# Moving the low-half weight split of the first down-projection unit of each MLP from GpSimd to VectorE

A Trainium2 kernel in raw Bass, reviewed for correctness before it was run.

## The reference

~~~python
import jax, jax.numpy as jnp
from jax import lax
import numpy as np
D_MODEL = 1024
BATCH = 1
SEQ = 512
DEPTH = 2
DEC_BATCH = 8
DEC_SEQ = 4
PAST_LEN = 4096
PAGE_SIZE = 128
N_MIXERS = 2
N_A = (DEPTH + 1) // 2
N_B = DEPTH // 2
H_A = 8
DV_A = D_MODEL // H_A
DK_A = DV_A // 2
CHUNK_A = 64
IN_A = 2 * H_A * DK_A + 2 * D_MODEL + 2 * H_A
CONV_W = 3
D_FF = 4 * D_MODEL
N_MOD = 6
EPS = 1e-6
kernel_name = "mlstm_shortconv_hybrid_step"
def rmsnorm(x, g):
    xf = x.astype(jnp.float32)
    y = xf * lax.rsqrt(jnp.mean(xf * xf, axis=-1, keepdims=True) + EPS)
    return y.astype(x.dtype) * g
def modulate(x, g, shift, scale):
    return rmsnorm(x, g) * (1 + scale[:, None, :]) + shift[:, None, :]
def mlstm_chunk(carry, xs):
    C0, n0, m0 = carry
    q, k, v, ig, lf = xs
    L = q.shape[2]
    b = jnp.cumsum(lf, axis=-1)
    causal = jnp.tril(jnp.ones((L, L), dtype=bool))
    dmat = jnp.where(causal, b[..., :, None] - b[..., None, :] + ig[..., None, :], -jnp.inf)
    inter = b + m0[..., None]
    m = jnp.maximum(inter, jnp.max(dmat, axis=-1))
    s = jnp.einsum('bhtd,bhsd->bhts', q, k) * jnp.exp(dmat - m[..., None])
    e_inter = jnp.exp(inter - m)
    num = jnp.einsum('bhts,bhse->bhte', s, v) + e_inter[..., None] * jnp.einsum('bhtd,bhde->bhte', q, C0)
    den = jnp.sum(s, axis=-1) + e_inter * jnp.einsum('bhtd,bhd->bht', q, n0)
    h = num / jnp.maximum(jnp.abs(den), jnp.exp(-m))[..., None]
    m_l = m[..., -1]
    a = jnp.exp(b[..., -1:] - b + ig - m_l[..., None])
    decay = jnp.exp(b[..., -1] + m0 - m_l)
    C1 = decay[..., None, None] * C0 + jnp.einsum('bhs,bhsd,bhse->bhde', a, k, v)
    n1 = decay[..., None] * n0 + jnp.einsum('bhs,bhsd->bhd', a, k)
    return (C1, n1, m_l), h
def mlstm_mixer(h, C0, n0, m0, w_in, b_gates, g_head, w_out):
    bn, t, _ = h.shape
    hk = H_A * DK_A
    p = (h @ w_in).astype(jnp.float32)
    q = p[..., :hk]
    k = p[..., hk:2 * hk] * (DK_A ** -0.5)
    v = p[..., 2 * hk:2 * hk + D_MODEL]
    o = p[..., 2 * hk + D_MODEL:2 * hk + 2 * D_MODEL]
    gates = p[..., 2 * hk + 2 * D_MODEL:] + b_gates.astype(jnp.float32)
    ig = gates[..., :H_A]
    lf = jax.nn.log_sigmoid(gates[..., H_A:])
    L = CHUNK_A if t % CHUNK_A == 0 else t
    nc = t // L
    def heads(z, d):
        return z.reshape(bn, t, H_A, d).transpose(0, 2, 1, 3)
    def chunks(z):
        return jnp.moveaxis(z.reshape(bn, H_A, nc, L, *z.shape[3:]), 2, 0)
    xs = (chunks(heads(q, DK_A)), chunks(heads(k, DK_A)), chunks(heads(v, DV_A)),
          chunks(ig.transpose(0, 2, 1)), chunks(lf.transpose(0, 2, 1)))
    init = (C0.astype(jnp.float32), n0.astype(jnp.float32), m0.astype(jnp.float32))
    (C1, n1, m1), hs = lax.scan(mlstm_chunk, init, xs)
    hs = jnp.moveaxis(hs, 0, 2).reshape(bn, H_A, t, DV_A)
    hs = hs * lax.rsqrt(jnp.mean(hs * hs, axis=-1, keepdims=True) + EPS)
    hs = hs.transpose(0, 2, 1, 3).reshape(bn, t, D_MODEL)
    y = (hs * g_head.astype(jnp.float32) * jax.nn.sigmoid(o)).astype(h.dtype)
    return y @ w_out, C1.astype(h.dtype), n1.astype(h.dtype), m1.astype(h.dtype)
def conv_mixer(h, buf, w_in, w_conv, w_out):
    t = h.shape[1]
    p = h @ w_in
    bg = p[..., :D_MODEL]
    cg = p[..., D_MODEL:2 * D_MODEL]
    xt = p[..., 2 * D_MODEL:]
    u = cg * xt
    full = jnp.concatenate([buf.astype(u.dtype), u], axis=1)
    y = w_conv[0] * full[:, 0:t]
    for j in range(1, CONV_W):
        y = y + w_conv[j] * full[:, j:j + t]
    return (bg * y) @ w_out, full[:, t:]
def trunk(x, c, C0s, n0s, m0s, bufs, ada_w, ada_b, norm_g, final_norm_g,
          mlstm_w_in, mlstm_b_gates, mlstm_head_g, mlstm_w_out,
          conv_w_in, conv_w, conv_w_out, mlp_w_up, mlp_w_down):
    new_C, new_n, new_m, new_buf = [], [], [], []
    for i in range(DEPTH):
        mod = (jax.nn.silu(c) @ ada_w[i] + ada_b[i]).reshape(c.shape[0], N_MOD, D_MODEL)
        hn = modulate(x, norm_g[i, 0], mod[:, 0], mod[:, 1])
        j = i // N_MIXERS
        if i % N_MIXERS == 0:
            out, C1, n1, m1 = mlstm_mixer(hn, C0s[j], n0s[j], m0s[j], mlstm_w_in[j],
                                          mlstm_b_gates[j], mlstm_head_g[j], mlstm_w_out[j])
            new_C.append(C1)
            new_n.append(n1)
            new_m.append(m1)
        else:
            out, b1 = conv_mixer(hn, bufs[j], conv_w_in[j], conv_w[j], conv_w_out[j])
            new_buf.append(b1)
        x = x + mod[:, 2][:, None, :] * out
        hn = modulate(x, norm_g[i, 1], mod[:, 3], mod[:, 4])
        f = jnp.square(jax.nn.relu(hn @ mlp_w_up[i])) @ mlp_w_down[i]
        x = x + mod[:, 5][:, None, :] * f
    return (rmsnorm(x, final_norm_g), jnp.stack(new_C), jnp.stack(new_n),
            jnp.stack(new_m), jnp.stack(new_buf))
def setup_inputs(seed: int = 0) -> dict:
    key = jax.random.key(seed)
    ks = jax.random.split(key, 24)
    def nrm(k, shape, s):
        return jax.random.normal(k, shape, jnp.float32) * s
    d = D_MODEL
    return {
        "x_prompt": nrm(ks[0], (BATCH, SEQ, d), 1.0),
        "x_sample": nrm(ks[1], (DEC_BATCH, DEC_SEQ, d), 1.0),
        "c_prompt": nrm(ks[2], (BATCH, d), 1.0),
        "c_sample": nrm(ks[3], (DEC_BATCH, d), 1.0),
        "state_mlstm_C": nrm(ks[4], (N_A, DEC_BATCH, H_A, DK_A, DV_A), DK_A ** -0.5),
        "state_mlstm_n": nrm(ks[5], (N_A, DEC_BATCH, H_A, DK_A), DK_A ** -0.5),
        "state_mlstm_m": nrm(ks[6], (N_A, DEC_BATCH, H_A), 1.0),
        "state_conv": nrm(ks[7], (N_B, DEC_BATCH, CONV_W - 1, d), 1.0),
        "ada_w": nrm(ks[8], (DEPTH, d, N_MOD * d), d ** -0.5),
        "ada_b": nrm(ks[9], (DEPTH, N_MOD * d), 0.02),
        "norm_g": 1.0 + nrm(ks[10], (DEPTH, 2, d), 0.02),
        "final_norm_g": 1.0 + nrm(ks[11], (d,), 0.02),
        "mlstm_w_in": nrm(ks[12], (N_A, d, IN_A), d ** -0.5),
        "mlstm_b_gates": jnp.concatenate([nrm(ks[13], (N_A, H_A), 0.1),
                                          3.0 + nrm(ks[14], (N_A, H_A), 0.1)], axis=-1),
        "mlstm_head_g": 1.0 + nrm(ks[15], (N_A, d), 0.02),
        "mlstm_w_out": nrm(ks[16], (N_A, d, d), d ** -0.5),
        "conv_w_in": nrm(ks[17], (N_B, d, 3 * d), d ** -0.5),
        "conv_w": nrm(ks[18], (N_B, CONV_W, d), CONV_W ** -0.5),
        "conv_w_out": nrm(ks[19], (N_B, d, d), d ** -0.5),
        "mlp_w_up": nrm(ks[20], (DEPTH, d, D_FF), d ** -0.5),
        "mlp_w_down": nrm(ks[21], (DEPTH, D_FF, d), D_FF ** -0.5),
    }
def reference(x_prompt, x_sample, c_prompt, c_sample, state_mlstm_C, state_mlstm_n,
              state_mlstm_m, state_conv, ada_w, ada_b, norm_g, final_norm_g,
              mlstm_w_in, mlstm_b_gates, mlstm_head_g, mlstm_w_out,
              conv_w_in, conv_w, conv_w_out, mlp_w_up, mlp_w_down):
    dt = x_prompt.dtype
    bp = x_prompt.shape[0]
    zC = jnp.zeros((N_A, bp, H_A, DK_A, DV_A), dt)
    zn = jnp.zeros((N_A, bp, H_A, DK_A), dt)
    zm = jnp.zeros((N_A, bp, H_A), dt)
    zb = jnp.zeros((N_B, bp, CONV_W - 1, D_MODEL), dt)
    y_prompt, prompt_C, prompt_n, prompt_m, prompt_conv = trunk(
        x_prompt, c_prompt, zC, zn, zm, zb, ada_w, ada_b, norm_g, final_norm_g,
        mlstm_w_in, mlstm_b_gates, mlstm_head_g, mlstm_w_out,
        conv_w_in, conv_w, conv_w_out, mlp_w_up, mlp_w_down)
    y_sample, sample_C, sample_n, sample_m, sample_conv = trunk(
        x_sample, c_sample, state_mlstm_C, state_mlstm_n, state_mlstm_m, state_conv,
        ada_w, ada_b, norm_g, final_norm_g,
        mlstm_w_in, mlstm_b_gates, mlstm_head_g, mlstm_w_out,
        conv_w_in, conv_w, conv_w_out, mlp_w_up, mlp_w_down)
    return (y_prompt, y_sample, prompt_C, prompt_n, prompt_m, prompt_conv,
            sample_C, sample_n, sample_m, sample_conv)
_drawn_inputs = setup_inputs
def setup_inputs(seed=0):
    import zlib
    import numpy as np
    out = dict(_drawn_inputs(seed))
    spreads = {}
    factors = {'final_norm_g': 2.752, 'mlstm_head_g': 6.181}
    for name, (base, spread) in spreads.items():
        noise = np.random.default_rng([zlib.crc32(name.encode()), seed]).standard_normal(out[name].shape)
        drawn = base * np.exp(spread * noise) if base else spread * noise
        out[name] = __import__('jax').numpy.asarray(drawn.astype(out[name].dtype))
    for name, factor in factors.items():
        out[name] = (out[name] * factor).astype(out[name].dtype)
    return out
~~~

## The kernel before

This version passed the check below.

Parts that the change does not touch are left out, as marked.

~~~python
import concourse.bass as bass
from concourse import mybir
from contextlib import ExitStack
F32 = mybir.dt.float32
F32R = mybir.dt.float32r
ALU = mybir.AluOpType
ACT = mybir.ActivationFunctionType
AX = mybir.AxisListType
P = 128
D = 1024
KT = D // P
SEQ, SB, ST = 512, 8, 4
PH, SH = SEQ // 2, SB * ST // 2
HALF = PH + SH
TOK = 2 * HALF
NS = SB * ST
NSEQ = 1 + SB
H, DK, DV = 8, 64, 128
DVA = DV + 1
NJ = SEQ // P
EPS = 1e-6
UPD = 6
UPD_AT = ((2, 2), (3, 1), (3, 6), (4, 3), (5, 1), (5, 6))
OG_LATE = 6
SSQ = 5
SLOTS, RAWS, ADAS, LEAD = 4, 2, 2, 3
NMOD = 6
DFF = 4 * D
QUARTERS = DFF // D
CONVW = 3
UROW = 2 + SEQ + SB * (2 + ST)
HALF_D = D // 2
XH = HALF + SB // 2 + 2
FIRST_STATS, FIRST_SPREAD, FIRST = (2, 1), (4, 1), 3
LAST_COL = HALF + PH - 1
T_QK, T_V, T_O, T_WOUT, T_MLP0, T_MLP0L, T_MLP0_LAST = 0, 8, 16, 24, 32, 48, 80
T_CG, T_XT, T_BG, T_COUT, T_MLP1, T_MLP1_LAST, T_END = 96, 104, 112, 120, 128, 176, 192
G_QK, G_V, G_O, G_WOUT, G_MLP0, G_MLP0L, G_MLP0_LAST = 0, 8, 16, 24, 32, 48, 80
G_CG, G_XT, G_BG, G_COUT, G_MLP1, G_MLP1_LAST = 96, 104, 112, 120, 128, 176
ADA_AFTER = {1: 0, 3: 1, 5: 2, 6: 3}
ADA_AFTER_O = {2: 0, 4: 1, 5: 2, 6: 3}
ADA_AFTER_W = {1: 0, 3: 1, 4: 2, 5: 3}
ADA_ORDER = (0, 1, 2, 4, 3, *range(5, 2 * NMOD))
ADA_RING = 16
BATCH = 5
GROUPS, GW, QW = 4, 32, 512
ADA_END = 2 * NMOD * KT
X_NORM0, X_Y, X_NORM1, X_NORM2, X_NORM3 = 0, 8, 16, 24, 32
FAST = (T_MLP0L, T_MLP0L + 16, T_MLP0_LAST, T_MLP1 + 16, T_MLP1 + 32, T_MLP1_LAST)
FAST0 = 3
T_RAW4 = T_MLP0L
SQUARE_AT = {3: (0,), 4: (1, 2), 5: (3,), 6: (4,), 7: (5, 6)}
RING = BATCH + 1
PAIRS, NP, GROUPS4 = 4, 7, 4
GROUP_LAST = (0, 2, 4, 6)
BANKS = ((0, 1, 2), (1, 3, 0), (3, 2, 1), (2, 0, 3))
HALF_FIRST = (0, 4, 1, 5, 2, 6, 3, 7)
SUMS_NEXT, SUMS_HI, SUMS_LOW = {0: 1, 2: 2, 3: 3}, {0: 0, 2: 1, 4: 2, 5: 3}, {0: 0, 1: 1, 3: 2, 4: 3}
def fast_of(t):
    for v, u in enumerate(FAST):
        if u <= t < u + KT:
            return v, u
    return None
def done(n):
    return n - KT * sum(u + KT <= n for u in FAST)
class Count:
    def __init__(self, engine, sem):
        self.engine, self.sem, self.n = engine, sem, 0
    def link(self, ins):
        ins.then_inc(self.sem, 1)
        self.n += 1
        self.engine.wait_ge(self.sem, self.n)
def halves(ap):
    return ap.rearrange("p (h c) -> p h c", h=2)
def prompt(ap):
    return halves(ap)[:, :, 0:PH]
def sample(ap):
    return halves(ap)[:, :, PH:HALF]
def sample4(ap):
    return sample(ap).rearrange("p h (b t) -> p h b t", t=ST)
def col(t):
    return (t // PH) * HALF + t % PH
def build_program(nc, ins, outs):
    ctx = ExitStack()
    with ctx:
        base = (nc.sbuf_base + 63) // 64 * 64
        mark = {"at": base}
# ... lines 88 to 100 left out
        def sem(name):
            return ctx.enter_context(nc.semaphore(name))
        ROW = TOK * 4
        at_x = region(KT * ROW)
        xT = sb("xT", [P, KT, TOK], at=at_x)
        NUMB = 2080
# ... lines 107 to 137 left out
        raw4 = sb("raw4", [P, 4, KT, P], at=mark["at"] - 4 * D * 4)
        at_w = region(2 * SLOTS * D * 4)
        wh = sb("wh", [P, SLOTS, KT, P], F32R, at=at_w)
        wl = sb("wl", [P, SLOTS, KT, P], F32R, at=at_w + SLOTS * D * 4)
        early0 = sb("early0", [P, 8, 2, QW], at=at_w)
        modT = sb("modT", [P, 2 * NMOD, KT, NSEQ])
# ... lines 144 to 216 left out
        OWN = {FIRST - 1: acc, FIRST: own[0], FIRST + 1: own[1]}
        XP = (None, XP1, XP2, XP2)
        XN = (None, (Yh, Yl), (Xh, Xl), (Xh, Xl))
        bcol = stat[:, 0, 0:FIRST]
        T_AT = (at_X, at_f)
# ... lines 222 to 232 left out
        G = ctx.enter_context(nc.psum_tensor("G", [P, 4, 512], F32))
        B = ctx.enter_context(nc.psum_tensor("B", [P, 4, 512], F32))
        B4, B5, B7, B6 = [B[:, i, :] for i in range(4)]
        rstd = B[:, 1:3, 0:HALF]
        SUMS = 500
# ... lines 238 to 246 left out
        xspill = nc.dram_tensor("xspill", [P, KT * TOK], F32, kind="Internal").ap()
        edec = nc.dram_tensor("edec", [H, SEQ - P], F32, kind="Internal").ap()
        negm = nc.dram_tensor("negm", [H, SEQ], F32, kind="Internal").ap()
# ... lines 250 to 254 left out
        s_au = sem("ada_tile_used")
        s_hi = sem("hi_ready")
        s_lo = sem("lo_ready")
        s_used = sem("tile_used")
        s_ev = sem("evacuated")
# ... lines 260 to 292 left out
        s_sd, s_sp = sem("sample_decay"), sem("sample_vector")
        s_ssc, s_spv, s_sht = sem("sample_scores"), sem("sample_numerators"), sem("sample_turned")
        s_srs = sem("sample_rs")
        s_kam, s_cu, s_upd, s_cud = sem("kam_ready"), sem("state_product"), sem("state_updated"), sem("all_state_updated")
        s_oldout = sem("sample_numerators_out")
        s_ssq = sem("head_squares_summed")
        s_selr = sem("selector")
        s_nm, s_row = sem("negM_rows_out"), [sem(f"negM_spread{i}") for i in range(2)]
        s_s, s_d, s_sel, s_pr = sem("scores"), sem("decay"), sem("masked"), sem("probs_ready")
        s_pv, s_num, s_sq, s_rs, s_hs = sem("pv"), sem("num_out"), sem("squares"), sem("head_rs"), sem("hs_ready")
        s_ht = sem("hs_turned")
        s_out = sem("stored")
        s_crin, s_crt, s_cre = sem("conv_rows_in"), sem("conv_rows_turned"), sem("conv_rows_out")
        s_ul, s_ult, s_ulo = sem("u_last"), sem("u_last_turned"), sem("u_last_out")
        s_fy, s_ft, s_fo = sem("final_gained"), sem("final_turned"), sem("final_first_half_out")
        s_fsa, s_fsv = sem("final_scaled_scalar"), sem("final_scaled_vector")
        s_raw4 = [sem(f"raw4_in{i}") for i in range(4)]
        s_ws, s_whi, s_wlo = sem("weight_sums"), sem("fast_hi"), sem("fast_lo")
        s_pu, s_part, s_cadd = sem("product_done"), sem("part_out"), sem("parts_added")
        s_c21, s_hsq, s_hfl = sem("c21_out"), sem("h_squared"), sem("h_low")
        s_tf, s_thi, s_tlo = sem("x_sums"), sem("x_sums_hi"), sem("x_sums_lo")
        s_usq = sem("first_squared")
        s_gn, s_xph, s_xp, s_xps, s_sc = sem("gain_ready"), sem("raw_x_high"), sem("raw_x"), sem("raw_x_samples"), sem("first_tiles_scaled")
        ctx.enter_context(nc.allow_non_contiguous_dma(reason="a few small loads of single elements"))
        block = ctx.enter_context(nc.Block())
        def at(n, j, per):
            return done(n) if j is None else j * per + n
        def split_wait(eng, t, j, per):
            eng.wait_ge(s_hi, at(t + 1, j, per))
            eng.wait_ge(s_lo, at(t + 1, j, per))
        def raw_wait(eng, t):
            if t < T_RAW4:
                eng.wait_ge(s_raw[t % RAWS], 16 * (t // RAWS + 1))
            else:
                eng.wait_ge(s_raw4[t % 4], 16 * ((t - T_RAW4) // 4 + 1))
        def raw_of(t):
            return raw[:, t % RAWS] if t < T_RAW4 else raw4[:, t % 4]
        def raw_used(eng, t, j=None, per=0):
            if t in (T_RAW4 + 2, T_RAW4 + 3):
                eng.wait_ge(s_au, BATCH * KT)
                return
            before = t - (RAWS if t < T_RAW4 + 4 else 4)
            if before < 0:
                return
            fast = fast_of(before)
            if fast is None:
                eng.wait_ge(s_lo, at(before + 1, j, per))
            else:
                v, u = fast
                eng.wait_ge(s_wlo, GROUPS4 * (PAIRS * v + (before - u) // 2 + 1))
        wh8, wl8 = [w[:, :, :, :].rearrange("p s (h k) c -> p (s h) (k c)", h=2) for w in (wh, wl)]
        def weights_in(u, p, i):
            b = 2 * (p % 2)
            if i == 0:
                return raw4[:, b:b + 1, 0:4, :].rearrange("p x k c -> p x (k c)"), 0, 1
            if i == 3:
                return raw4[:, b:b + 2, 4:8, :].rearrange("p x k c -> p x (k c)"), 5, 7
            return wsum[:, 2 * i - 2:2 * i, :], 2 * i - 1, 2 * i + 1
        def ada_fetch(queue, a):
            n, quad, k = ADA_ORDER[a // KT], a // 4 % 2, 2 * (a % 4)
            src = ins["ada_w"][n // NMOD].rearrange("(k p) n -> p k n", p=P)
            c = n % NMOD * D + QW * quad
            queue.dma_start(ada_tile(a), src[:, k:k + 2, c:c + QW])\
                .then_inc(s_ada2[a % ADAS] if a >= RING * KT else s_bat if a >= BATCH * KT else s_ada[a % ADAS] if a >= ADA_RING else s_early[a], 16)
        @block.sync
        def _(sp):
            def fetch(t, w, c, j=None, per=0):
                raw_used(sp, t, j, per)
                nc.sync.dma_start(raw_of(t), w.rearrange("(k p) n -> p k n", p=P)[:, :, bass.ds(c, P)])\
                    .then_inc(s_raw[t % RAWS] if t < T_RAW4 else s_raw4[t % 4], 16)
            def unit(t0, w, c0, j=None, per=0, order=range(KT)):
                if t0 in FAST:
                    for i, m in enumerate(HALF_FIRST):
                        fetch(t0 + i, w, c0 + P * m)
                    return
                for m in order:
                    fetch(t0 + m, w, c0 + P * m, j, per)
            w_in, w_out = ins["mlstm_w_in"][0], ins["mlstm_w_out"][0]
            nc.sync.dma_start(crow[0:1, :], ins["c_prompt"]).then_inc(s_cin, 16)
# ... lines 372 to 407 left out
            for a in range(H // 2):
                fetch(T_MLP0 + a, up[0], a * P)
                if a < H // 2 - 1:
                    sp.wait_ge(s_upd, SB * (a + 1))
                else:
                    sp.wait_ge(s_cud, 1)
                nc.sync.dma_start(state_rows(outs[6][0], a), C0[:, :, a, 0:DV]).then_inc(s_out, 16)
            unit(T_MLP0, up[0], 0, order=range(4, KT))
            unit(T_MLP0 + 8, down_rows(0, 0), 0)
            sp.wait_ge(s_nout, 1)
            nc.sync.dma_start(outs[7][0].rearrange("b (a h) d -> (b a) (h d)", h=2), nrow[0:SB * H // 2, :]).then_inc(s_out, 16)
# ... lines 419 to 429 left out
            for q in range(QUARTERS - 1):
                unit(T_MLP1 + 16 * q, up[1], q * D + D)
                unit(T_MLP1 + 16 * q + 8, down_rows(1, q + 1), 0)
            unit(T_MLP1_LAST, up[1], 0)
            unit(T_MLP1_LAST + 8, down_rows(1, 0), 0)
# ... lines 435 to 445 left out
        def _(act):
            chain = Count(act, s_a)
            def hi(t, j=None, per=0):
                if t >= T_END:
                    return
# ... lines 451 to 457 left out
                elif t >= SLOTS:
                    act.wait_ge(s_used, at(t - SLOTS + 1, j, per))
                else:
                    act.wait_ge(s_au, 8)
                nc.scalar.activation(wh[:, t % SLOTS], raw_of(t), ACT.Copy).then_inc(s_hi, 1)
            def hi_group(u, p, i):
                v = FAST.index(u)
# ... lines 465 to 472 left out
                else:
                    act.wait_ge(s_used, done(u - SLOTS + i + 1))
                src, b0, b1 = weights_in(u, p, i)
                nc.scalar.activation(wh8[:, b0:b1, :], src, ACT.Copy).then_inc(s_whi, 1)
# ... lines 477 to 578 left out
            def batch_next(n, i):
                act.wait_ge(s_used, done(T_MLP0 + FIRST))
                for a in range(KT * n + 2 * i, KT * n + 2 * i + 2):
                    ada_fetch(nc.scalar, a)
# ... lines 583 to 796 left out
            for m in range(KT):
                if m >= 1:
                    decays(m - 1)
                hi(T_V + m + LEAD)
                if m >= 3:
                    turned_out(m - 3)
# ... lines 803 to 813 left out
            for m in range(KT):
                if m == 0:
                    decays(H - 1)
                hi(T_O + m + LEAD)
                if m <= 1:
                    turned_out(H - 3 + m)
# ... lines 820 to 830 left out
            mixed(T_WOUT, G_WOUT, 4, None, ada_after=ADA_AFTER_W, raws=1)
            first_unit(1, T_MLP0, G_MLP0, 0, 1, first_relu, to_own(ACT.Relu), ada=5, squares=0)
            unit(T_MLP0 + 8, G_MLP0 + 8, None, sums=0, ada=6)
            for q in range(QUARTERS - 2):
                fast_up(T_MLP0L + 16 * q, 7 + 2 * q)
# ... lines 836 to 848 left out
            act.wait_ge(s_ult, 1)
            for i, bank in enumerate((B4, B6)):
                last = nc.scalar.activation(urows[:, i * 512:(i + 1) * 512], bank[0:2 * NSEQ, :], ACT.Copy)
            last.then_inc(s_ulo, 1)
# ... lines 853 to 856 left out
            for q in range(QUARTERS - 1):
                if q == 0:
                    first_unit(3, T_MLP1, G_MLP1, 1, 1, first_relu, to_own(ACT.Relu), squares=1)
                else:
                    fast_up(T_MLP1 + 16 * q)
                unit(T_MLP1 + 16 * q + 8, G_MLP1 + 16 * q + 8, None, sums=1 if q == 0 else None)
            fast_up(T_MLP1_LAST)
            unit(T_MLP1_LAST + 8, G_MLP1_LAST + 8, None)
            act.wait_ge(s_ft, 1)
            for j, bank in enumerate((B4, B5, B6, B7)):
                last = nc.scalar.activation(yrow[:, j, 0:HALF_D], bank, ACT.Copy)
            last.then_inc(s_fo, 1)
            act.wait_ge(s_rms, 5)
            act.wait_ge(s_ft, 3)
            act.wait_ge(s_fo, 1)
            for j in range(2):
                scale = rms[:, 1, j:j + 1]
                nc.scalar.activation(yrow[:, j, HALF_D:], G[:, j, :], ACT.Identity, scale=scale)
                nc.scalar.activation(yrow[:, j, 0:HALF_D], yrow[:, j, 0:HALF_D], ACT.Identity, scale=scale).then_inc(s_fsa, 1)
        @block.gpsimd
        def _(pool):
            chain = Count(pool, s_p)
            def lo(t, j=None, per=0):
                if t >= T_END or fast_of(t) is not None:
                    return
                pool.wait_ge(s_hi, at(t + 1, j, per))
                nc.gpsimd.tensor_tensor(wl[:, t % SLOTS], raw_of(t), wh[:, t % SLOTS].bitcast(F32),
                                        ALU.subtract).then_inc(s_lo, 1)
            def lows(t0, t1, j=None, per=0):
                for t in range(t0, t1):
                    lo(t, j, per)
            def norm_power(n):
                pool.wait_ge(s_stat, n + 1)
                nc.gpsimd.tensor_tensor(rms[:, 1, :], rms[:, 0, :], mhalf[:, :], ALU.pow).then_inc(s_rms, 1)
            chain.link(nc.gpsimd.memset(ident[:, :], 0.0))
            nc.gpsimd.affine_select(out=ident[:, :], in_=ident[:, :], compare_op=ALU.not_equal, fill=1.0, base=0,
                                    pattern=[[-1, P]], channel_multiplier=1)
            nc.gpsimd.memset(mhalf[:, :], -0.5)
            nc.gpsimd.memset(ones[:, :], 1.0)
            nc.gpsimd.memset(rms[:, 1, :], 1.0)
            chain.link(nc.gpsimd.memset(cpad[:, :, :], 0.0))
            chain.link(nc.gpsimd.memset(mask_b[:, :], 1.0))
            chain.link(nc.gpsimd.affine_select(out=mask_b[:, :], in_=mask_b[:, :], compare_op=ALU.is_ge, fill=0.0, base=0,
                                               pattern=[[-ST, SB]], channel_multiplier=1))
            chain.link(nc.gpsimd.affine_select(out=mask_b[:, :], in_=mask_b[:, :], compare_op=ALU.is_ge, fill=0.0, base=ST - 1,
# ... lines 902 to 911 left out
            norm_power(0)
            lows(T_QK, T_V + LEAD)
            pool.wait_ge(s_mod, 3)
            pool.wait_ge(s_rv, 3)
# ... lines 916 to 941 left out
            for h in range(-1, H):
                if h >= 1:
                    head_power(h - 1)
                if h >= 0:
                    mask(h)
                lo(T_V + LEAD + h + 1)
                if h == 3:
                    pool.wait_ge(s_sd, 1)
# ... lines 950 to 960 left out
            nc.gpsimd.memset(qbd[:, :, :, :], 0.0).then_inc(s_srs, 1)
            lows(T_O + LEAD + 1, T_O + LEAD + 4)
            masked_keys(0)
            pool.wait_ge(s_sp, 4)
            nc.gpsimd.tensor_tensor(stat[:, 3, 0:H // 4], stat[:, 2, 0:H // 4], mhalf[:, 0:H // 4], ALU.pow).then_inc(s_rs, 1)
            lows(T_O + LEAD + 4, T_WOUT)
            masked_keys(1)
            lows(T_WOUT, T_WOUT + LEAD + 3)
            masked_keys(2)
            lows(T_WOUT + LEAD + 3, T_WOUT + LEAD + 4)
            masked_keys(3)
            lows(T_WOUT + LEAD + 4, T_WOUT + LEAD + 8)
            norm_power(1)
            pool.wait_ge(s_diag, 2)
            lows(T_MLP0 + LEAD, T_MLP0L + LEAD)
            lows(T_MLP0L + LEAD, T_CG + LEAD)
            norm_power(2)
            pool.wait_ge(s_diag, 3)
            lo(T_CG + LEAD)
            pool.wait_ge(s_used, done(T_CG + 2))
            nc.gpsimd.memset(u[:, :, 0:2], 0.0).then_inc(s_cre, 1)
            lows(T_CG + LEAD + 1, T_MLP1 + LEAD)
            norm_power(3)
            pool.wait_ge(s_diag, 4)
            lows(T_MLP1 + LEAD, T_END)
            norm_power(4)
        @block.vector
        def _(dve):
            chain = Count(dve, s_v)
            V = nc.vector
            mids = {"n": 0}
            def mid(ins_, j=None, per=0):
                ins_.then_inc(s_mid, 1)
                mids["n"] += 1
                dve.wait_ge(s_mid, mids["n"])
            def first_low(v, g0):
                for m in range(KT):
                    dve.wait_ge(s_usq, KT * v + m + 1)
                    dve.wait_ge(s_dr, done(g0 + m))
                    src = OWN.get(m, stage[(g0 + m) % 2])
                    V.tensor_tensor(Hl[:, m, :], src[:, :], Hh[:, m, :].bitcast(F32), ALU.subtract).then_inc(s_dr, 1)
            def drain_square(hi_out, lo_out, other):
                def drain(m, g, j, per):
                    dve.wait_ge(s_used, at(g + 1, j, per))
                    ps, o = slot(g), halves(other[:, m, :])
                    dve.wait_ge(s_dr, at(g, j, per))
                    V.tensor_tensor(halves(hi_out[:, m, :]), ps, o, ALU.mult)
                    V.tensor_tensor(halves(sqb[:, :]), ps, o, ALU.mult).then_inc(s_ev, 1)
                    dve.wait_ge(s_ev, at(g + 1, j, per))
                    V.tensor_tensor(lo_out[:, m, :], sqb[:, :], hi_out[:, m, :].bitcast(F32), ALU.subtract)\
                        .then_inc(s_dr, 1)
                return drain
            def residual(gate, stats_before=None):
                def drain(m, g, j, per):
                    dve.wait_ge(s_used, at(g + 1, j, per))
                    dve.wait_ge(s_dr, at(g, j, per))
                    ps = slot(g)
                    gt = modT[:, gate, m, :]
                    mid(V.tensor_tensor(
                        small_s[:, :].rearrange("p (h b t) -> p h b t", h=2, t=ST),
                        ps[:, :, PH:HALF].rearrange("p h (b t) -> p h b t", t=ST),
                        gt[:, 1:NSEQ].rearrange("p (h b) -> p h b", h=2).unsqueeze(3).broadcast_to((P, 2, ST, ST)),
                        ALU.mult), j, per)
                    V.scalar_tensor_tensor(prompt(xT[:, m, :]), ps[:, :, 0:PH], gt[:, 0:1], prompt(xT[:, m, :]),
                                           ALU.mult, ALU.add).then_inc(s_ev, 1)
                    V.tensor_tensor(sample(xT[:, m, :]), sample(xT[:, m, :]),
                                    small_s[:, :].rearrange("p (h c) -> p h c", h=2), ALU.add).then_inc(s_dr, 1)
                    if stats_before is not None:
                        dve.wait_ge(s_dr, done(g + 1))
                        squares(m, stats_before)
                return drain
            def squares(m, n):
# ... lines 1033 to 1035 left out
                else:
# ... lines 1037 to 1040 left out
                    else:
                        chain.link(ins_)
            def unit(g0, drain, j=None, per=0):
                for m in range(KT):
                    drain(m, g0 + m, j, per)
            def combine(n):
                dve.wait_ge(s_au, KT * (n + 1))
# ... lines 1048 to 1064 left out
            X_OF = (X_NORM0, X_NORM1, X_NORM2, X_NORM3)
# ... lines 1066 to 1080 left out
            def norm_samples_lo(n):
                dve.wait_ge(s_smh, n + 1)
                V.tensor_tensor(samples_of(Xl), samp[:, :, :].rearrange("p k (h c) -> p k h c", h=2),
                                samples_of(Xh).bitcast(F32), ALU.subtract)
            packed = samp[:, :, :].rearrange("p k (h c) -> p k h c", h=2)
            by_seq = samp[:, :, :].rearrange("p k (b t) -> p k b t", t=ST)
            def raw_shifts(n, layer, which):
# ... lines 1088 to 1091 left out
                for cols, src in ((slice(HALF, c1), modT[:, sh, :, 1:NSEQ].rearrange("p k (h b) -> p k h b", h=2)),
                                  (slice(c1, XH), modT[:, sh, :, 0:1].unsqueeze(3).broadcast_to((P, KT, 2, XH - c1)))):
                    chain.link(V.tensor_copy(hi_[:, :, :, cols], src))
                    V.tensor_tensor(lo_[:, :, :, cols], src, hi_[:, :, :, cols].bitcast(F32), ALU.subtract)
            def raw_samples(n, k0, k1):
                hi_, lo_ = [samples_of(t)[:, k0:k1] for t in XP[n]]
                chain.link(V.tensor_copy(packed[:, k0:k1], samples_of(xT)[:, k0:k1]))
                chain.link(V.tensor_tensor(by_seq[:, k0:k1], by_seq[:, k0:k1], seq_cols(gain)[:, k0:k1], ALU.mult))
                chain.link(V.tensor_copy(hi_, packed[:, k0:k1]))
                V.tensor_tensor(lo_, packed[:, k0:k1], hi_.bitcast(F32), ALU.subtract).then_inc(s_xps, 1)
            def raw_lo(n, k):
                dve.wait_ge(s_xph, KT * (n - 1) + k + 1)
# ... lines 1104 to 1124 left out
            def norm_apply(n, layer, which, t0, g0):
# ... lines 1126 to 1139 left out
                for k in range(KT):
# ... lines 1141 to 1146 left out
                    V.scalar_tensor_tensor(prompt(xl[:, k, :]), prompt(hb[k % 2][:, :]), modT[:, sh, k, 0:1],
                                           prompt(xh[:, k, :].bitcast(F32)), ALU.add, ALU.subtract).then_inc(s_kx, 1)
                    if k == 0:
                        scaled(1)
# ... lines 1151 to 1168 left out
            def lo_group(u, p, i):
                n = PAIRS * FAST.index(u) + p
                dve.wait_ge(s_whi, GROUPS4 * n + i + 1)
                src, b0, b1 = weights_in(u, p, i)
                V.tensor_tensor(wl8[:, b0:b1, :], src, wh8[:, b0:b1, :].bitcast(F32), ALU.subtract).then_inc(s_wlo, 1)
            def add_part(u, p, c, i, j):
                n = PAIRS * FAST.index(u) + p
# ... lines 1176 to 1180 left out
            def h_low(u, p):
                n = PAIRS * FAST.index(u) + p
                dve.wait_ge(s_hsq, n + 1)
                hi_, lo_ = [t[:, :, :].rearrange("p (a m) c -> p a m c", m=PAIRS)[:, :, p, :] for t in (Hh, Hl)]
                V.tensor_tensor(lo_, comb[p % 2][:, :, :].rearrange("p (a h) c -> p a (h c)", h=2), hi_.bitcast(F32), ALU.subtract).then_inc(s_hfl, 1)
            def fast_up(u):
                for p in range(PAIRS):
# ... lines 1188 to 1206 left out
            def x_sums(n, i, xh, xl):
# ... lines 1208 to 1220 left out
                chain.link(V.scalar_tensor_tensor(tsum[:, 1, :], tsum[:, 0, :], -1.0, b22, ALU.mult, ALU.subtract))
                V.scalar_tensor_tensor(tsum[:, 3, :], tsum[:, 1, :], -1.0, b21, ALU.mult, ALU.subtract).then_inc(s_tf, 1)
            def x_sums_low(n, i):
                dve.wait_ge(s_thi, PAIRS * n + i + 1)
                V.tensor_tensor(Tl[n][:, i], tsum[:, :, :], Th[n][:, i].bitcast(F32), ALU.subtract).then_inc(s_tlo, 1)
            dve.wait_ge(s_silu, 1)
            chain.link(V.tensor_scalar(cexp[:, :, :], cexp[:, :, :], 1.0, None, ALU.add))
# ... lines 1228 to 1240 left out
            dve.wait_ge(s_gs, 1)
            V.tensor_tensor(gl[:, :, :], graw[:, :, :], gh[:, :, :].bitcast(F32), ALU.subtract).then_inc(s_gs, 1)
            dve.wait_ge(s_root, 1)
            dve.wait_ge(s_xt, KT)
# ... lines 1245 to 1255 left out
            for k in range(KT):
# ... lines 1257 to 1264 left out
                V.tensor_tensor(prompt(Xl[:, k, :]), prompt(hb[k % 2][:, :]), prompt(Xh[:, k, :].bitcast(F32)),
                                ALU.subtract).then_inc(s_kx, 1)
            dve.wait_ge(s_gp, 1)
            dve.wait_ge(s_gin, 80)
            R = [r[:, :] for r in rows]
# ... lines 1270 to 1304 left out
            KS = DK ** -0.5
# ... lines 1306 to 1393 left out
            def gated(m):
# ... lines 1395 to 1404 left out
                chain.link(V.tensor_copy(part(Yh[:, m, :]), part(hsT[:, m, :])))
                V.tensor_tensor(part(Yl[:, m, :]), part(hsT[:, m, :]), part(Yh[:, m, :].bitcast(F32)), ALU.subtract).then_inc(s_kx, 1)
            head_factor(H - 1)
            head_done(H - 1)
# ... lines 1409 to 1445 left out
            chain.link(V.tensor_copy(all_s(Yh, OG_LATE), all_s(hsT, OG_LATE)))
            V.tensor_tensor(all_s(Yl, OG_LATE), all_s(hsT, OG_LATE), all_s(Yh, OG_LATE).bitcast(F32), ALU.subtract).then_inc(s_ys, 1)
            for m in range(OG_LATE, KT):
                gated(m)
# ... lines 1450 to 1459 left out
            for m in range(KT):
                if m % 4 == 0:
                    dve.wait_ge(s_back[m // 4], 16 * 4)
                mixer_residual(m, G_WOUT + m, None, 0)
                for g in [g for g, (t, k) in enumerate(UPD_AT) if t == m + 1]:
                    update_states(g)
                if m == KT - 3:
                    combine(4)
                raw_step(1, m, 0, 1)
            dve.wait_ge(s_cud, 1)
            dve.wait_ge(s_upd, SB * H // 2 - 1)
            V.tensor_copy(nall[:, 0:SB * H // 2].rearrange("p (b a) -> p b a", b=SB), C0[:, :, :, DV]).then_inc(s_nfin, 1)
            norm_apply(1, 0, 1, T_MLP0, G_MLP0)
            dve.wait_ge(s_out, 16 * STORES_STATE)
            first_low(0, G_MLP0)
            dve.wait_ge(s_nsum, 1)
            V.tensor_copy(nrow[:, :], B5[0:(SB + 1) * H // 2, 0:P]).then_inc(s_nout, 1)
            combine(5)
            dve.wait_ge(s_mod, 6)
            x_sums(0, 0, Yh, Yl)
            down = residual(5)
            for q in range(QUARTERS - 1):
                for m in range(KT):
                    down(m, G_MLP0 + 16 * q + 8 + m, None, 0)
                    if q == 0:
                        if m in SUMS_LOW:
                            x_sums_low(0, SUMS_LOW[m])
                        if m in SUMS_NEXT:
                            x_sums(0, SUMS_NEXT[m], Yh, Yl)
                    before_fast(FAST[q], m)
                combine(6 + 2 * q)
                fast_up(FAST[q])
                if q < QUARTERS - 2:
                    combine(7 + 2 * q)
            combine(11)
            norm_gain(2, 1, 0)
            down_residual = residual(5, 2)
            for m in range(KT):
                down_residual(m, G_MLP0_LAST + 8 + m, None, 0)
                raw_step(2, m, 1, 0)
            norm_apply(2, 1, 0, T_CG, G_CG)
            for m in range(KT):
                dve.wait_ge(s_ev, done(G_CG + m + 1))
                dve.wait_ge(s_dr, done(G_CG + m))
                V.memset(small_s[:, 0:1], 0.0).then_inc(s_dr, 1)
            dve.wait_ge(s_cre, 2)
            cw = lambda w, m: par1[:, 16 + w * KT + m:17 + w * KT + m]
# ... lines 1507 to 1528 left out
                V.tensor_copy(ulast[:, m, 2:2 * NSEQ].rearrange("p (b r) -> p b r", r=2), us[:, :, ST:ST + 2])\
                    .then_inc(s_dr, 1)
            dve.wait_ge(s_dr, done(G_BG))
            unit(G_BG, drain_square(Hh, Hl, yc))
            norm_gain(3, 1, 1)
            conv_residual = residual(NMOD + 2, 3)
            for m in range(KT):
                conv_residual(m, G_COUT + m, None, 0)
                raw_step(3, m, 1, 1)
            norm_apply(3, 1, 1, T_MLP1, G_MLP1)
            for q in range(QUARTERS - 1):
                if q == 0:
                    first_low(1, G_MLP1)
                    dve.wait_ge(s_out, 16 * (STORES_STATE + 4))
                    x_sums(1, 0, Xh, Xl)
                else:
                    fast_up(T_MLP1 + 16 * q)
                down = residual(NMOD + 5)
                for m in range(KT):
                    down(m, G_MLP1 + 16 * q + 8 + m, None, 0)
                    if q == 0:
                        if m in SUMS_LOW:
                            x_sums_low(1, SUMS_LOW[m])
                        if m in SUMS_NEXT:
                            x_sums(1, SUMS_NEXT[m], Xh, Xl)
                    before_fast(FAST[FAST0 + q], m)
            fast_up(T_MLP1_LAST)
            last_residual = residual(NMOD + 5, 4)
            for m in range(KT):
                last_residual(m, G_MLP1_LAST + 8 + m, None, 0)
                if m == KT - 1:
                    dve.wait_ge(s_acc, 4)
                    V.tensor_copy(small_s[:, :].rearrange("p (h c) -> p h c", h=2), sample(acc[:, :])).then_inc(s_acc, 1)
                V.tensor_scalar(fin[:, m, :].rearrange("p (h c) -> p h c", h=2), prompt(xT[:, m, :]), par1[:, m:m + 1], None, ALU.mult)
                V.tensor_scalar(fin_s[:, m, :].rearrange("p (h c) -> p h c", h=2), sample(xT[:, m, :]), par1[:, m:m + 1], None,
                                ALU.mult).then_inc(s_fy, 1)
            dve.wait_ge(s_sum, 4)
            V.tensor_scalar(rms[:, 0, :], G[:, 3, 0:NJ + 1], 1.0 / D, EPS, ALU.mult, ALU.add).then_inc(s_stat, 1)
            dve.wait_ge(s_rms, 5)
            dve.wait_ge(s_ft, 3)
            dve.wait_ge(s_fo, 1)
            for j, bank in ((2, B4), (3, B5)):
                scale = rms[:, 1, j:j + 1]
                V.tensor_scalar(yrow[:, j, HALF_D:], bank, scale, None, ALU.mult)
                V.tensor_scalar(yrow[:, j, 0:HALF_D], yrow[:, j, 0:HALF_D], scale, None, ALU.mult).then_inc(s_fsv, 1)
            for half, bank in enumerate((B7, B6)):
                last = V.tensor_scalar(yrow_s[:, half * HALF_D:(half + 1) * HALF_D], bank[0:NS, :], rms[0:NS, 1, NJ:NJ + 1], None, ALU.mult)
            last.then_inc(s_fsv, 1)
        @block.tensor
        def _(pe):
# ... lines 1579 to 1581 left out
            def tile(t, g, xh, xl, j, per_t, per_g, between=None, before_last=None):
                s = t % SLOTS
                split_wait(pe, t, j, per_t)
                if g >= 2:
                    pe.wait_ge(s_ev, at(g - 1, j, per_g))
                for k in range(KT):
                    first, final = k == 0, k == KT - 1
                    if final and before_last is not None:
                        before_last()
                    for w, x, st, en in ((wh, xh, first, False), (wh, xl, False, False), (wl, xh, False, final)):
                        for hf in range(2):
                            last = mm(G[:, 2 * (g % 2) + hf, 0:HALF], w[:, s, k, :], x[:, k, hf * HALF:(hf + 1) * HALF],
                                      start=st, stop=en)
                    if final:
                        last.then_inc(s_used, 1)
                    if between is not None:
                        between(k)
            PAIR_AHEAD = 5
            IN_STEP = (*((k, o) for k in range(PAIR_AHEAD) for o in range(2)),
# ... lines 1601 to 1603 left out
            def pair_steps(t, g, xh, xl, width, order, free, ready, between=None):
                for k, o in order:
# ... lines 1606 to 1608 left out
                    if o == 0:
                        ready(k)
                    s, q = (t + o) % SLOTS, 2 * ((g + o) % 2)
                    first, final = k == 0, k == KT - 1
                    for w, x, st, en in ((wh, xh, first, False), (wh, xl, False, False), (wl, xh, False, final)):
                        for hf in range(2):
                            last = mm(G[:, q + hf, 0:width], w[:, s, k, :], x[:, k, hf * width:(hf + 1) * width],
                                      start=st, stop=en)
                    if final:
                        last.then_inc(s_used, 1)
                    if between is not None:
                        between(k, o)
            def slots_drained(g):
# ... lines 1622 to 1775 left out
            def x_ready(x0):
                return lambda k: pe.wait_ge(s_kx, x0 + k + 1)
            def drained(g0, j=None, per=0):
                return lambda k: pe.wait_ge(s_dr, at(g0 + k + 1, j, per))
            pe.wait_ge(s_const, 1)
            pe.wait_ge(s_cin, 32)
# ... lines 1782 to 1945 left out
            O_STEPS = {(1, 0): lambda: turn_head(H - 2), (1, 5): lambda: turn_head(H - 1), (3, 1): sample_numerators, (6, 2): sample_turned}
# ... lines 1947 to 2056 left out
STORES_STATE = 1 + H // 2
N_STORES = STORES_STATE + 2 + 2 + NJ + 1
_INS = ["x_prompt", "x_sample", "c_prompt", "c_sample", "state_mlstm_C", "state_mlstm_n", "state_mlstm_m", "state_conv",
        "ada_w", "ada_b", "norm_g", "final_norm_g", "mlstm_w_in", "mlstm_b_gates", "mlstm_head_g", "mlstm_w_out",
        "conv_w_in", "conv_w", "conv_w_out", "mlp_w_up", "mlp_w_down"]
_OUTS = [(1, SEQ, D), (SB, ST, D), (1, 1, H, DK, DV), (1, 1, H, DK), (1, 1, H), (1, 1, 2, D),
         (1, SB, H, DK, DV), (1, SB, H, DK), (1, SB, H), (1, SB, 2, D)]
def kernel(**inputs):
# ... lines 2065 to 2069 left out
    for name in _INS:
        a = np.ascontiguousarray(inputs[name])
        arrays[f"in_{name}"] = a
        args[name] = nc.dram_tensor(f"in_{name}", a.shape, mybir.dt.from_np(a.dtype), kind="ExternalInput").ap()
    outs = [nc.dram_tensor(f"out_{i}", s, F32, kind="ExternalOutput").ap() for i, s in enumerate(_OUTS)]
# ... lines 2075 to 2078 left out
~~~

## The change

Each weight tile outside the fast units is split into a rounded high part, written by ScalarE, and a low remainder, which GpSimd computes as raw minus high. For tiles 40–47 and 136–143, the first down-projection unit of each MLP, the change moves that subtraction to VectorE, which does it faster. VectorE does three of the tiles inside `first_low` and five inside the residual drains, three tiles ahead of their use. A new semaphore `s_dlo` counts these tiles, and `low_wait` sends each consumer to the right semaphore and corrects the `s_lo` counts for the tiles that GpSimd now skips.

~~~diff
--- before.py
+++ after.py
@@ -62,8 +62,14 @@
             return v, u
     return None
 def done(n):
     return n - KT * sum(u + KT <= n for u in FAST)
+DLO = (T_MLP0 + 8, T_MLP1 + 8)
+def dlo_of(t):
+    for v, u in enumerate(DLO):
+        if u <= t < u + KT:
+            return KT * v + t - u
+    return None
 class Count:
     def __init__(self, engine, sem):
         self.engine, self.sem, self.n = engine, sem, 0
     def link(self, ins):
@@ -310,17 +316,23 @@
         s_ws, s_whi, s_wlo = sem("weight_sums"), sem("fast_hi"), sem("fast_lo")
         s_pu, s_part, s_cadd = sem("product_done"), sem("part_out"), sem("parts_added")
         s_c21, s_hsq, s_hfl = sem("c21_out"), sem("h_squared"), sem("h_low")
         s_tf, s_thi, s_tlo = sem("x_sums"), sem("x_sums_hi"), sem("x_sums_lo")
+        s_dlo = sem("lo_by_vector")
         s_usq = sem("first_squared")
         s_gn, s_xph, s_xp, s_xps, s_sc = sem("gain_ready"), sem("raw_x_high"), sem("raw_x"), sem("raw_x_samples"), sem("first_tiles_scaled")
         ctx.enter_context(nc.allow_non_contiguous_dma(reason="a few small loads of single elements"))
         block = ctx.enter_context(nc.Block())
         def at(n, j, per):
             return done(n) if j is None else j * per + n
+        def low_wait(eng, t):
+            if dlo_of(t) is not None:
+                eng.wait_ge(s_dlo, dlo_of(t) + 1)
+            else:
+                eng.wait_ge(s_lo, done(t + 1) - KT * sum(u + KT <= t for u in DLO))
         def split_wait(eng, t, j, per):
             eng.wait_ge(s_hi, at(t + 1, j, per))
-            eng.wait_ge(s_lo, at(t + 1, j, per))
+            low_wait(eng, t)
         def raw_wait(eng, t):
             if t < T_RAW4:
                 eng.wait_ge(s_raw[t % RAWS], 16 * (t // RAWS + 1))
             else:
@@ -335,9 +347,9 @@
             if before < 0:
                 return
             fast = fast_of(before)
             if fast is None:
-                eng.wait_ge(s_lo, at(before + 1, j, per))
+                low_wait(eng, before)
             else:
                 v, u = fast
                 eng.wait_ge(s_wlo, GROUPS4 * (PAIRS * v + (before - u) // 2 + 1))
         wh8, wl8 = [w[:, :, :, :].rearrange("p s (h k) c -> p (s h) (k c)", h=2) for w in (wh, wl)]
@@ -876,9 +888,9 @@
         @block.gpsimd
         def _(pool):
             chain = Count(pool, s_p)
             def lo(t, j=None, per=0):
-                if t >= T_END or fast_of(t) is not None:
+                if t >= T_END or fast_of(t) is not None or dlo_of(t) is not None:
                     return
                 pool.wait_ge(s_hi, at(t + 1, j, per))
                 nc.gpsimd.tensor_tensor(wl[:, t % SLOTS], raw_of(t), wh[:, t % SLOTS].bitcast(F32),
                                         ALU.subtract).then_inc(s_lo, 1)
@@ -992,14 +1004,19 @@
             def mid(ins_, j=None, per=0):
                 ins_.then_inc(s_mid, 1)
                 mids["n"] += 1
                 dve.wait_ge(s_mid, mids["n"])
+            def low(t):
+                dve.wait_ge(s_hi, done(t + 1))
+                V.tensor_tensor(wl[:, t % SLOTS], raw_of(t), wh[:, t % SLOTS].bitcast(F32), ALU.subtract).then_inc(s_dlo, 1)
             def first_low(v, g0):
                 for m in range(KT):
                     dve.wait_ge(s_usq, KT * v + m + 1)
                     dve.wait_ge(s_dr, done(g0 + m))
                     src = OWN.get(m, stage[(g0 + m) % 2])
                     V.tensor_tensor(Hl[:, m, :], src[:, :], Hh[:, m, :].bitcast(F32), ALU.subtract).then_inc(s_dr, 1)
+                    if m + LEAD >= KT:
+                        low(DLO[v] + m + LEAD - KT)
             def drain_square(hi_out, lo_out, other):
                 def drain(m, g, j, per):
                     dve.wait_ge(s_used, at(g + 1, j, per))
                     ps, o = slot(g), halves(other[:, m, :])
@@ -1481,8 +1498,10 @@
             for q in range(QUARTERS - 1):
                 for m in range(KT):
                     down(m, G_MLP0 + 16 * q + 8 + m, None, 0)
                     if q == 0:
+                        if m + LEAD < KT:
+                            low(DLO[0] + m + LEAD)
                         if m in SUMS_LOW:
                             x_sums_low(0, SUMS_LOW[m])
                         if m in SUMS_NEXT:
                             x_sums(0, SUMS_NEXT[m], Yh, Yl)
@@ -1546,8 +1565,10 @@
                 down = residual(NMOD + 5)
                 for m in range(KT):
                     down(m, G_MLP1 + 16 * q + 8 + m, None, 0)
                     if q == 0:
+                        if m + LEAD < KT:
+                            low(DLO[1] + m + LEAD)
                         if m in SUMS_LOW:
                             x_sums_low(1, SUMS_LOW[m])
                         if m in SUMS_NEXT:
                             x_sums(1, SUMS_NEXT[m], Xh, Xl)
~~~

## The check

The check is the build for the chip, then a run in the instruction-level simulator with its race detector on. The run must end, and the outputs must be finite and agree with the reference within bounds. The ways it can end:

A. it passes
B. a data race: two accesses to the same memory (SBUF, PSUM or DRAM) that nothing orders, a PSUM bank conflict among them
C. a semaphore race: a wait that different increments can meet, or an increment or clear that is not ordered with a wait and can change what the wait sees
D. deadlock or hang: instructions wait on each other for ever, whether the build finds the cycle, the simulator stops, or the run times out
E. NaN or inf turns up in an output or on the way
F. wrong values: finite, but they differ from the reference by more than the check allows
G. a read of memory that was never written or still holds another tile's data, or an access out of bounds
H. the build refuses the kernel: no space, an operand or instruction that the hardware rules do not allow, or a check of the builder such as low-precision accumulation
I. the chip stops the program with an error

## The review, before the run

**Counts.** `DLO` is (40, 136).
- `first_low` emits `low` for m = 5, 6, 7, which are tiles 40–42 (136–138 for v = 1). The drain loop emits m = 0..4, tiles 43–47 (139–143). That is eight increments per unit in tile order, so `dlo_of(t) + 1` matches.
- For t = 132, `done(133) - 8` = 133 − 24 − 8 = 101, which is the number of tiles GpSimd has split by then.
- `low` waits `s_hi >= done(t + 1)`. This is 41..48 for the first unit and 113..120 for the second, and both match ScalarE's counts.
- `s_lo` now has only GpSimd increments and `s_dlo` only VectorE ones. No wait can be met by a mixed set.

**wl slots.** Tile t overwrites the slot of t − 4. ScalarE's `hi(t)` waits on `s_used` for t − 4, and `low` waits on that `hi`. This orders the write after both the earlier GpSimd write and the PE read. PE waits `s_dlo` through `split_wait`. Safe.

**Raw slots, memory order.** `raw_used` waits for the low part of the previous tenant. The low part implies the high part, so both readers have finished. Safe for races.

**Operands and numerics.** The new subtract is the same operation, with the same F32R output, as in `first_low` and `lo_group`, which VectorE already runs. No new uninitialised read appears.

**Progress in the drain loop (q = 0).** Tile 43 needs `low(43)`, after the drain of tile 40. Tile 47 needs `low(47)`, after the drain of tile 44.
- `fetch(45)` needs `low(43)`, `fetch(47)` needs `low(45)`, `fetch(48)` needs `low(46)` and `fetch(49)` needs `low(47)`.
- `low` stands before `x_sums_low` and `before_fast` in each trip. The ScalarE steps that `x_sums_low` waits for after step 0 (2, 4 and 5 by `SUMS_HI`) can therefore get their raw tiles.
- `before_fast` is not shown. It closes only if it first needs raw tile 49 at m = 4 or later, which is likely.

**Progress in `first_low`, v = 0: the doubtful place.** Tiles below `T_RAW4` = 48 share only `RAWS` = 2 raw slots.
- `fetch(42)` calls `raw_used` with before = 40, which is now `s_dlo >= 1`. That increment is `low(40)`, issued after the m = 5 body of `first_low`.
- That body waits `s_usq >= KT * v + m + 1` = 6, so it needs square number 5.
- `SQUARE_AT` puts squares 5 and 6 in step 7: `7: (5, 6)`. Square 5 must come before the evacuation of tile 7, because 5 and 7 share `stage[1]`.
- With `LEAD` = 3, step 7 of ScalarE's first unit also issues `hi(32 + 7 + 3)` = `hi(42)`, which must wait for raw tile 42.

If `hi` stands ahead of the squares in that step, there is a closed ring. ScalarE at `hi(42)` waits for the DMA of tile 42. The sync queue waits for `s_dlo` 1. VectorE waits for `s_usq` 6. ScalarE cannot issue square 5 until `hi(42)` ends.

Before the change `fetch(42)` depended on GpSimd's `lo(40)`, which needed only `hi(40)`, so the ring did not exist. The body of `first_unit` is left out. In the visible loops `hi` stands near the top of the step, before the turned-out work. It also has no reason to wait behind squares, since tile 38 has been used by then. If the squares come first, the ring is open and the code runs.

**v = 1.** Tiles 136 and up use four raw slots. `fetch(138)` and `fetch(139)` depend on GpSimd's tiles 134 and 135. `fetch(140)` needs `low(136)`, but ScalarE asks for it only in the next unit. No ring.

**Least trust:** `low(40)` placed behind the sixth square, with two raw slots gating `hi(42)`.

Chances: A 35%, B 3%, C 2%, D 53%, E 1%, F 3%, G 1%, H 1%, I 1%.

Forecast: D.

## The result

The version deadlocked.

~~~text
DeadlockException: Deadlock detected!
simulate(): machine quiescent with 17 timeline(s) still parked — deadlock:
  core 0 I-1218: parked on SemWait { wait: SyncWait { sync_type: semaphore, id: 100, ant_name: Some("raw_in0"), wait_mode: sem_ge_imm, wait_value: Some(352), wait_reg: None }, receive_overhead_ns: 4 }
  core 0 I-2731: parked on SemWait { wait: SyncWait { sync_type: semaphore, id: 124, ant_name: Some("hi_ready"), wait_mode: sem_ge_imm, wait_value: Some(49), wait_reg: None }, receive_overhead_ns: 35 }
  core 0 I-2733: parked on DeviceAcquire { device: Engine { engine: Pool, component: WAIT_STAGE }, role: OTHER, parts: DeviceParts { mask: 65535, mode: 0 } }
  core 0 I-2735: parked on DeviceAcquire { device: Engine { engine: Pool, component: WAIT_STAGE }, role: OTHER, parts: DeviceParts { mask: 65535, mode: 0 } }
  core 0 I-2737: parked on DeviceAcquire { device: Engine { engine: Pool, component: WAIT_STAGE }, role: OTHER, parts: DeviceParts { mask: 65535, mode: 0 } }
  core 0 I-2739: parked on DeviceAcquire { device: Engine { engine: Pool, component: WAIT_STAGE }, role: OTHER, parts: DeviceParts { mask: 65535, mode: 0 } }
  core 0 I-2741: parked on DeviceAcquire { device: Engine { engine: Pool, component: WAIT_STAGE }, role: OTHER, parts: DeviceParts { mask: 65535, mode: 0 } }
  core 0 I-2743: parked on DeviceAcquire { device: Engine { engine: Pool, component: WAIT_STAGE }, role: OTHER, parts: DeviceParts { mask: 65535, mode: 0 } }
  core 0 I-2745: parked on DeviceAcquire { device: Engine { engine: Pool, component: WAIT_STAGE }, role: OTHER, parts: DeviceParts { mask: 65535, mode: 0 } }
  core 0 I-2747: parked on DeviceAcquire { device: Engine { engine: Pool, component: WAIT_STAGE }, role: OTHER, parts: DeviceParts { mask: 65535, mode: 0 } }
  core 0 I-2755: parked on DeviceAcquire { device: Engine { engine: Pool, component: ISSUE_QUEUE }, role: OTHER, parts: DeviceParts { mask: 65535, mode: 0 } }
  core 0 I-307: parked on SemWait { wait: SyncWait { sync_type: semaphore, id: 249, ant_name: Some("lo_by_vector"), wait_mode: sem_ge_imm, wait_value: Some(1), wait_reg: None }, receive_overhead_ns: 0 }
  core 0 I-3739: parked on SemWait { wait: SyncWait { sync_type: semaphore, id: 250, ant_name: Some("first_squared"), wait_mode: sem_ge_imm, wait_value: Some(6), wait_reg: None }, receive_overhead_ns: 11 }
  core 0 I-8800: parked on SemWait { wait: SyncWait { sync_type: semaphore, id: 249, ant_name: Some("lo_by_vector"), wait_mode: sem_ge_imm, wait_value: Some(1), wait_reg: None },
~~~

## The repair

A later version passed the same check. Against the failing version:

~~~diff
--- before.py
+++ after.py
@@ -1008,20 +1008,20 @@
             def low(t):
                 dve.wait_ge(s_hi, done(t + 1))
                 V.tensor_tensor(wl[:, t % SLOTS], raw_of(t), wh[:, t % SLOTS].bitcast(F32), ALU.subtract).then_inc(s_dlo, 1)
             def first_low(v, g0):
                 for m in range(KT):
                     dve.wait_ge(s_usq, KT * v + m + 1)
                     dve.wait_ge(s_dr, done(g0 + m))
                     src = OWN.get(m, stage[(g0 + m) % 2])
                     V.tensor_tensor(Hl[:, m, :], src[:, :], Hh[:, m, :].bitcast(F32), ALU.subtract).then_inc(s_dr, 1)
-                    if m + LEAD >= KT:
-                        low(DLO[v] + m + LEAD - KT)
+                    if KT - LEAD <= m + 1 < KT:
+                        low(DLO[v] + m + 1 + LEAD - KT)
             def drain_square(hi_out, lo_out, other):
                 def drain(m, g, j, per):
                     dve.wait_ge(s_used, at(g + 1, j, per))
                     ps, o = slot(g), halves(other[:, m, :])
                     dve.wait_ge(s_dr, at(g, j, per))
                     V.tensor_tensor(halves(hi_out[:, m, :]), ps, o, ALU.mult)
                     V.tensor_tensor(halves(sqb[:, :]), ps, o, ALU.mult).then_inc(s_ev, 1)
                     dve.wait_ge(s_ev, at(g + 1, j, per))
                     V.tensor_tensor(lo_out[:, m, :], sqb[:, :], hi_out[:, m, :].bitcast(F32), ALU.subtract)\
~~~

## Why

**The fault.** It is the place of the first VectorE split in `first_low`:

`if m + LEAD >= KT:` / `low(DLO[v] + m + LEAD - KT)`

With `KT` = 8 and `LEAD` = 3 the first call is at m = 5, for tile 40. It stands after `dve.wait_ge(s_usq, KT * v + m + 1)`, which for v = 0 and m = 5 asks for six squares.

**The waits in the message.**
- `raw_in0` >= 352. In `raw_wait`, 16 * (t // 2 + 1) = 352 gives t // 2 = 21. Slot 0 holds even tiles, so t = 42.
- `lo_by_vector` >= 1, twice. `dlo_of(t) + 1` = 1 means t = 40. Two waits can ask for this: `raw_used` for fetch 42 (42 − `RAWS` = 40) and `split_wait` for tile 40.
- `first_squared` >= 6. This is `first_low` at m = 5.
- `hi_ready` >= 49. GpSimd now skips 40–47 as well as the fast tiles 48–55, so its next tile is 56, and `done(57)` = 49. The other Pool entries queue behind it.

The engines of the semaphore waits are inferred from these waits and the order of the blocks. The message names only Pool.

**The ring, in code order.**
- On the sync queue, the fetch of tile 42 stands after its wait for `s_dlo` 1.
- On VectorE, `low(40)` stands after the wait for six squares.
- On ScalarE, the high split of tile 42 stands before square number 5, the sixth. The body of `first_unit` is not printed, but the tool settles this order. ScalarE is parked on raw tile 42 while `s_usq` has not reached 6, and each engine takes its instructions in order.

So ScalarE waits for the DMA of tile 42. The sync queue, which would issue it, waits for `low(40)`. VectorE, which would run `low(40)`, waits for a square that ScalarE has not reached. TensorE waiting for tile 40 and GpSimd waiting for tile 56 are consequences. Before the change GpSimd made the low part of tile 40, and its `lo` waits for the high part and for no square, so the ring was open.

**The repair.** `if KT - LEAD <= m + 1 < KT:` with `low(DLO[v] + m + 1 + LEAD - KT)` moves the three calls one trip earlier. Tiles 40, 41 and 42 now follow m = 4, 5 and 6, and m = 7 has none.

The failing run itself shows that `low(40)` can be reached there. VectorE was parked at m = 5, so it had passed the m = 4 wait for five squares. ScalarE was parked at tile 42, so it had split tiles 0 to 41, and `low(40)` needs only `s_hi` >= 41. With `low(40)` done, fetch 42 goes out, ScalarE passes tile 42, and squares 5 and 6 follow. `low(41)` comes after square 5 and `low(42)` after square 6. The fetches that they gate directly are those of 43 and 44, whose high splits belong to the next unit if the lead stays at three.

This is a cure: the edge that closed the ring is gone and no wait was weakened. The passing run confirms it.

**Not at fault.** `low_wait`, the `s_lo` correction, the skip in GpSimd's `lo` and the calls in the drain loops for 43–47 are unchanged by the repair. The shift also touches v = 1, where it was not needed by count. From tile 48 on four raw slots are in use, so fetch 138 depends on GpSimd's tile 134. A version with only v = 0 shifted was not run.

**Not settled.** The exact lines of `hi` and of the squares in `first_unit` are not printed, and the tool's list is cut before all 17 timelines.

## On a chip

Yes, by the code it would hang on a chip too: the ring consists of semaphore waits in the program order of three queues, and no timing opens it. The Trainium skill's "Debugging Trainium Hangs" lists an unsatisfiable set of semaphore waits as a cause of hangs; no run on a chip is shown.

## The review in hindsight

The review named the fault and forecast D. The deciding step was following the raw slot rather than the new semaphore's totals: "`fetch(42)` calls `raw_used` with before = 40, which is now `s_dlo >= 1`", and then asking what stands ahead of `low(40)` on VectorE. That gave six squares, and `SQUARE_AT` placed square 5 in step 7, the same step as the high split of tile 42.

The tool printed these three waits among others: `raw_in0` 352, `lo_by_vector` 1 and `first_squared` 6.

The review left 35% for a pass because the order of `hi` and the squares within a step was in left-out lines. That doubt was stated openly, and the inference from the visible loops, where `hi` stands near the top of the step, turned out right. Its counts for `s_lo` and `s_hi` and its view that v = 1 has no such ring agree with a recount. The latter was not tested alone.

## What to carry to other kernels

When work moves from one engine to another, list everything that now stands ahead of it in the new engine's program order, because those waits become conditions for every consumer of the work. Correct totals on a new semaphore do not show progress: here all counts matched and the program still locked. Follow the release of each reused buffer as well as the use of the result; with two raw slots, the low part of tile t gates the fetch of tile t + 2, and through it the engine that feeds the mover.
